# A change to a kernel

A Trainium2 kernel in Tile for eight cores. Each change is traced through the code before it is run; then its result is given, and at the end why.

## The inputs

From the reference program:

~~~python
D_MODEL = 2048
BATCH = 1
SEQ = 512
DEPTH = 1
MIX_W = D_MODEL
POOL_W = MIX_W // 4
POOL_WINDOWS = (2, 4, 8, 16)
POOL_GROUP = POOL_W // len(POOL_WINDOWS)
GLA_W = MIX_W // 4
GLA_HEADS = 4
GLA_DV = GLA_W // GLA_HEADS
GLA_DK = GLA_DV // 2
GLA_RANK = 16
GLA_GATE_NORM = 16.0
GLA_CHUNK = 64
NSA_W = MIX_W // 2
NSA_HEAD_DIM = 64
NSA_HEADS = NSA_W // NSA_HEAD_DIM
NSA_GROUPS = 4
NSA_KV_W = NSA_GROUPS * NSA_HEAD_DIM
CMP_BLOCK = 32
CMP_STRIDE = 16
CMP_HIDDEN = 256
SLC_BLOCK = 64
N_SELECT = 16
WINDOW = 512
NSA_QBLOCK = 32
FORCE_BONUS = 100.0
FFN_HIDDEN = -(-8 * D_MODEL // (3 * 256)) * 256
EPS = 1e-6
IN_SIZES = (
    POOL_W,
    GLA_HEADS * GLA_DK,
    GLA_HEADS * GLA_DK,
    GLA_W,
    GLA_W,
    GLA_RANK,
    NSA_W,
    NSA_KV_W, NSA_KV_W,
    NSA_KV_W, NSA_KV_W,
    NSA_KV_W, NSA_KV_W,
    NSA_HEADS * 3,
)
IN_W = sum(IN_SIZES)
kernel_name = 'hybrid_pool_gla_nsa_block'
_drawn_inputs = setup_float32
def setup_float32(seed: int = 0) -> dict:
    key = jax.random.key(0)
    ks = jax.random.split(key, 20)
    f32 = jnp.float32
    nrm = lambda k, shape, scale: jax.random.normal(k, shape, f32) * scale
    L, D = DEPTH, D_MODEL
    return {
        'x': nrm(ks[0], (BATCH, SEQ, D), 1.0),
        'c': nrm(ks[1], (BATCH, D), 1.0),
        'norm_mix_gain': 1.0 + nrm(ks[2], (L, D), 0.05),
        'norm_ffn_gain': 1.0 + nrm(ks[3], (L, D), 0.05),
        'w_mod': nrm(ks[4], (L, D, 6 * D), 0.5 * D ** -0.5),
        'b_mod': nrm(ks[5], (L, 6 * D), 0.02),
        'w_in': nrm(ks[6], (L, D, IN_W), D ** -0.5),
        'w_out': nrm(ks[7], (L, MIX_W, D), MIX_W ** -0.5),
        'pool_w': nrm(ks[8], (L, len(POOL_WINDOWS), POOL_GROUP, POOL_GROUP), POOL_GROUP ** -0.5),
        'pool_scale': 1.0 + nrm(ks[9], (L, POOL_W), 0.1),
        'gla_w_gk_up': nrm(ks[10], (L, GLA_RANK, GLA_HEADS * GLA_DK), GLA_RANK ** -0.5),
        'gla_b_gk': nrm(ks[11], (L, GLA_HEADS * GLA_DK), 0.02),
        'gla_norm_gain': 1.0 + nrm(ks[12], (L, GLA_DV), 0.05),
        'nsa_q_gain': 1.0 + nrm(ks[13], (L, NSA_HEAD_DIM), 0.05),
        'nsa_k_gain': 1.0 + nrm(ks[14], (L, 3, NSA_HEAD_DIM), 0.05),
        'nsa_cmp_pos': nrm(ks[15], (L, 2, CMP_BLOCK, NSA_HEAD_DIM), 0.02),
        'nsa_cmp_w1': nrm(ks[16], (L, 2, CMP_BLOCK * NSA_HEAD_DIM, CMP_HIDDEN), (CMP_BLOCK * NSA_HEAD_DIM) ** -0.5),
        'nsa_cmp_w2': nrm(ks[17], (L, 2, CMP_HIDDEN, NSA_HEAD_DIM), CMP_HIDDEN ** -0.5),
        'w_ffn_in': nrm(ks[18], (L, D, 2 * FFN_HIDDEN), D ** -0.5),
        'w_ffn_out': nrm(ks[19], (L, FFN_HIDDEN, D), FFN_HIDDEN ** -0.5),
    }
def setup_float32(seed=0):
    import zlib
    import numpy as np
    out = dict(_drawn_inputs(seed))
    spreads = {}
    factors = {'norm_mix_gain': 4.135,
     'norm_ffn_gain': 3.877,
     'pool_scale': 4.072,
     'gla_w_gk_up': 3.573,
     'gla_b_gk': 38.889,
     'gla_norm_gain': 8.0,
     'nsa_q_gain': 8.0,
     'nsa_k_gain': 8.0,
     'nsa_cmp_pos': 34.26}
    for name, (base, spread) in spreads.items():
        noise = np.random.default_rng([zlib.crc32(name.encode()), seed]).standard_normal(out[name].shape)
        drawn = base * np.exp(spread * noise) if base else spread * noise
        out[name] = jnp.asarray(drawn.astype(out[name].dtype))
    for name, factor in factors.items():
        out[name] = (out[name] * factor).astype(out[name].dtype)
    return out
def setup_inputs():
    return {k: jnp.asarray(v).astype(jnp.bfloat16) for k, v in setup_float32(0).items()}
~~~

## The kernel

This version passes the check below. Parts that the changes do not touch are left out, as marked.

~~~python
from contextlib import ExitStack
import ml_dtypes
import numpy as np
import concourse.bass as bass
import concourse.tile as tile
from concourse import mybir
BF = mybir.dt.bfloat16
F32 = mybir.dt.float32
ACT = mybir.ActivationFunctionType
ALU = mybir.AluOpType
AX = mybir.AxisListType
GROUPS = [list(range(8))]
NEG = -30000.0
EPS = 1e-6
ds = bass.ds
def input_shard_spec():
    ab = ("core_a", "core_b")
    all8 = ("core_a", "core_b", "hbm")
    return {
        "norm_mix_gain": (None, all8),
        "norm_ffn_gain": (None, all8),
        "w_out": (None, None, all8),
# ... lines 23 to 29 left out
def _tables():
    q = np.arange(128)
    ident = np.eye(128)
    mask_q = np.where(q[None, :] > q[:, None], NEG, 0.0)
    mask_k = mask_q.T.copy()
    blk = np.kron(np.eye(2), np.ones((64, 64)))
    j = np.arange(64)
    gmask = np.tile(np.where(j[:, None] <= j[None, :], 1.0, 0.0), (2, 1))
# ... lines 38 to 43 left out
    cmask_k[:32] = cm.T
    shared = np.concatenate([ident, mask_q, mask_k, blk, gmask, cmask_q, cmask_k], axis=1)
    krow = np.zeros((5, 544))
    krow[0] = 1.0
# ... lines 48 to 74 left out
def kernel(tc, ins, outs):
    with ExitStack() as ctx:
        _body(ctx, tc, tc.nc, ins, outs[0])
def _body(ctx, tc, nc, ins, out):
# ... lines 79 to 84 left out
    pid = nc.partition_id()
    grp = pid // 2
    par = pid % 2
    last_op = {}
    ordered = [False]
    def chain_on(engine, fn):
        def call(*args, **kw):
            i = fn(*args, **kw)
            if ordered[0] and engine in last_op:
                tc.add_manual_dep(
                    i.ins,
                    last_op[engine].ins.name,
                    mybir.DependencyInfo(mybir.DependencyClass.NoSync, mybir.DependencyReason.SCHED_ONLY),
                    reason="issue order",
                )
            last_op[engine] = i
            return i
        return call
    class Ordered:
        def __init__(self, engine, nm):
            self.engine, self.nm = engine, nm
        def __getattr__(self, name):
            return chain_on(self.nm, getattr(self.engine, name))
    act = chain_on("act", nc.scalar.activation)
    V = Ordered(nc.vector, "dve")
    G = nc.gpsimd
    PE = nc.tensor
    def sync_dep(later, earlier):
        tc.add_manual_dep(
            later.ins,
            earlier.ins.name,
            mybir.DependencyInfo(mybir.DependencyClass.Sync, mybir.DependencyReason.DATA),
            reason="issue order",
        )
    def after(later, earlier):
        tc.add_manual_dep(
            later.ins,
            earlier.ins.name,
            mybir.DependencyInfo(mybir.DependencyClass.NoSync, mybir.DependencyReason.SCHED_ONLY),
            reason="issue order",
        )
# ... lines 126 to 129 left out
    def psP(shape=(128, 512), dtype=F32):
        return psp.tile(list(shape), dtype, tag="pp", name="pp")
    def psG(shape=(128, 512), dtype=F32):
        return psg.tile(list(shape), dtype, tag="pg", name="pg")
    def psS(shape=(128, 512), dtype=F32):
        return pss.tile(list(shape), dtype, tag="ps", name="ps")
    last_pe = [None]
    strict = [False]
    def chained(i):
        if strict[0] and last_pe[0] is not None:
            after(i, last_pe[0])
        last_pe[0] = i
        return i
    def mm(*args, **kw):
        return chained(PE.matmul(*args, **kw))
    def tp(*args):
        return chained(PE.transpose(*args))
    def warm(n, psum=None):
        p = (psum or psP)()
        for _ in range(n):
            mm(p[:], lhsT=ident, rhs=shared[:, 0:512], start=True, stop=True)
    P = lambda shape, dt, name: persist.tile(shape, dt, name=name)
    shared = P([128, 1216], BF, "shared")
    ident = shared[:, 0:128]
    mask_q = shared[:, 128:256]
    mask_k = shared[:, 256:384]
    blk1 = shared[:, 384:512]
    gmask = shared[:, 512:576]
    cmask_q = shared[:, 576:704]
    cmask_k = shared[:, 704:1216]
# ... lines 160 to 181 left out
    rowA = row[:]
    prm = P([128, 16], F32, "prm")
    big = ctx.enter_context(tc.sbuf_pool(name="big", bufs=1))
    right = ExitStack()
    keep = ctx.enter_context(tc.sbuf_pool(name="keep", bufs=1, side="right"))
    proj = right.enter_context(tc.sbuf_pool(name="proj", bufs=1, side="right"))
    hT = proj.tile([128, 16, 512], BF, name="hT")
    wT = proj.tile([128, 16, 390], BF, name="wT")
    xo = proj.tile([128, 4, 256], BF, name="xo")
    wdp = ExitStack()
    wD = wdp.enter_context(tc.sbuf_pool(name="wd", bufs=1, side="right")).tile([128, 16, 592], BF, name="wD")
    wmA = keep.tile([128, 2, 16, 256], BF, name="wmA", tag="wma")
# ... lines 194 to 202 left out
    def send(dst, src, pattern):
        sem = next(sem_it)
        inc = c1.remote_dma_broadcast_einops(dst, src, remote_sem=sem, repeat=pattern)
        return lambda: c1.wait_inc(sem, inc, acquire=[dst])
    ep = persist
    x_sb = [big.tile([128, 2048], BF, name=f"x_sb{i}", offset=4096 * i) for i in range(4)]
    cc = ep.tile([128, 16], BF, name="cc")
    brow = ep.tile([8, 256], BF, name="brow")
    bcol = ep.tile([128, 2, 8], F32, name="bcol")
    sqj = [big.tile([128, 2048], BF, name=f"sqj{i}", offset=16384 + 4096 * i) for i in range(2)]
    ssx = ep.tile([128, 8], F32, name="ssx")
    modA = ep.tile([128, 8, 4], F32, name="modA")
    modc = ep.tile([128, 4], F32, name="modc")
    cs = ep.tile([128, 16], F32, name="cs")
    ct = ep.tile([128, 16], F32, name="ct")
# ... lines 218 to 224 left out
    def load_x(i):
        return nc.sync.dma_start(x_sb[i][:], ins["x"][0, i * 128 : (i + 1) * 128, :])
# ... lines 227 to 232 left out
    raw = keep.tile([128, 8], BF, name="raw")
    cw2 = keep.tile([128, 2, 2, 64], BF, name="cw2")
    gkup = keep.tile([128, 2, 64], BF, name="gkup")
    pw = keep.tile([128, 64], BF, name="pw")
    band = keep.tile([128, 3, 128], BF, name="band")
    posr = keep.tile([16, 2, 128], BF, name="posr")
# ... lines 239 to 244 left out
    G.dma_start(raw[0:64, 4:5], pcol(ins["gla_norm_gain"][:, :]))
    V.memset(prm[64:128, 2:3], 0.0)
    V.memset(prm[0:64, 8:9], 0.125)
    V.memset(prm[64:128, 8:9], 1.0)
    V.memset(prm[0:64, 9:10], 1.0 / 16)
    V.memset(prm[64:128, 9:10], -1.0 / 16)
    V.memset(eps_t[:], EPS)
    V.memset(one_t[:], 1.0)
    V.memset(ones_bf[:], 1.0)
    V.memset(zeros_bf[:], 0.0)
    V.memset(ones8[:], 1.0)
    V.tensor_copy(id32[:], ident)
    def log_sigmoid(dst, src, tmp):
        act(tmp, src, ACT.Abs)
        act(tmp, tmp, ACT.Exp, scale=-1.0)
        act(tmp, tmp, ACT.Ln, bias=one_t[0 : tmp.shape[0], :])
        V.scalar_tensor_tensor(dst, src, 0.0, tmp, op0=ALU.min, op1=ALU.subtract)
    log_sigmoid(cs[:], cc[:], ct[:])
    act(cs[:], cs[:], ACT.Exp)
    V.tensor_mul(csb[:], cs[:], cc[:])
    pb0 = psG((128, 2, 8), BF)
    for h in range(2):
        tp(pb0[:, h, :], brow[:, h * 128 : h * 128 + 128], ident[0:8, 0:8])
    V.tensor_copy(bcol[:], pb0[:])
    def x_stat(i):
        act(sqj[i % 2][:], x_sb[i][:], ACT.Square, accum_out=ssx[:, i : i + 1])
        act(ssx[:, 4 + i : 5 + i], ssx[:, i : i + 1], ACT.Ln, scale=1.0 / 2048, bias=eps_t[:])
        act(ssx[:, 4 + i : 5 + i], ssx[:, 4 + i : 5 + i], ACT.Exp, scale=-0.5)
    def x_scale(i):
        V.tensor_scalar(x_sb[i][:], x_sb[i][:], ssx[:, 4 + i : 5 + i], None, op0=ALU.mult)
    def x_half(i, hf, on_act=False):
        pt = (psS if hf else psP)((128, 8, 128), BF)
        for k in range(8):
            kk = hf * 8 + k
            tp(pt[:, k, :], x_sb[i][:, kk * 128 : (kk + 1) * 128], ident)
        dst = hT[:, hf * 8 : hf * 8 + 8, i * 128 : (i + 1) * 128]
        if on_act:
            act(dst, pt[:], ACT.Copy)
        else:
            V.tensor_copy(dst, pt[:])
    def x_modulate(t, ks, on_act=False):
        for k in ks:
            r, h = k // 2, k % 2
            v = hT[:, k, 256 * t : 256 * t + 256]
            if on_act:
                act(v, v, ACT.Identity, scale=modA[:, r, 2 + h : 3 + h], bias=modA[:, r, h : h + 1])
            else:
                V.tensor_scalar(v, v, modA[:, r, 2 + h : 3 + h], modA[:, r, h : h + 1], op0=ALU.mult, op1=ALU.add)
    strict[0] = ordered[0] = True
    x_stat(0)
    x_stat(1)
    pA = psG((128, 4))
    def mod_a(j):
        for h in range(2):
            for k in range(16):
                mm(pA[:, 2 * j + h : 2 * j + h + 1], lhsT=wmA[:, j, k, h * 128 : h * 128 + 128], rhs=csb[:, k : k + 1], start=(k == 0), stop=(k == 15))
    x_scale(0)
    x_half(0, 0)
    x_half(0, 1)
    mod_a(0)
    x_scale(1)
    x_half(1, 0)
    mod_a(1)
    V.tensor_tensor(modc.rearrange("p (j h) -> p j h", j=2), pA.rearrange("p (j h) -> p j h", j=2), bcol[:, :, 0:2].rearrange("p h j -> p j h"), op=ALU.add)
    V.scalar_tensor_tensor(modc[:, 2:4], modc[:, 2:4], 1.0, bcol[:, :, 6], op0=ALU.add, op1=ALU.mult)
    pr0 = psG((128, 128))
    tp(pr0[0:4, :], modc[:], id32[:])
    rowA_w = V.tensor_copy(rowA, pr0[0:4, :])
    got_a = send(gatA, rowA, "R q p -> S q R p")
    trig_a = c1.last_trigger
    x_half(1, 1)
    after(G.tensor_copy(prm[:, 3:4], raw[:, 3:4]), trig_a)
    got_a()
    after(G.dma_start(raw[64:128, 4:5], pcol(ins["pool_scale"][:, :])), trig_a)
    for r in range(2):
        after(G.dma_start(raw[64 * r : 64 * r + 64, 1:2], pcol(ins["nsa_k_gain"][0, r + 1 : r + 2, :])), trig_a)
        after(G.dma_start(raw[64 * r : 64 * r + 64, 0:1], pcol(ins["nsa_q_gain"][:, :])), trig_a)
    after(G.dma_start(raw[0:64, 2:3], pcol(ins["nsa_k_gain"][0, 0:1, :])), trig_a)
    after(G.dma_start(posr[:], ins["nsa_cmp_pos"][0].rearrange("v (j a) d -> j v (a d)", a=2)), trig_a)
    for kv in range(2):
        after(G.dma_start(cw2[:, kv], ins["nsa_cmp_w2"][0, kv].rearrange("(j p) h -> p j h", p=128)), trig_a)
    x_stat(2)
    x_stat(3)
    warm(2, psG)
    pm = psG((128, 8, 4))
    for r in range(8):
        tp(pm[:, r, :], gatA[:, r, :], id32[0:4, 0:4])
    V.tensor_copy(modA[:], pm[:])
    warm(4, psG)
    after(G.tensor_copy(prm[:, 0:2], raw[:, 0:2]), trig_a)
    after(G.tensor_copy(prm[0:64, 2:3], raw[0:64, 2:3]), trig_a)
    after(G.tensor_copy(prm[:, 4:5], raw[:, 4:5]), trig_a)
    G.tensor_scalar(prm[:, 0:1], prm[:, 0:1], 0.125, None, op0=ALU.mult)
    win = ins["w_in"][0].rearrange("(k p) n -> p k n", p=128)
    def wcol(dst, off, w, eng=nc.sync):
        return eng.dma_start(dst, win[:, :, ds(off, w)])
    cols = [
        (wD[:, :, 512:576], 1536 + pid * 64, 64),
        (wD[:, :, 576:592], 2048, 16),
        (wD[:, :, 384:448], 512 + grp * 64, 64),
        (wD[:, :, 448:512], 768 + grp * 64, 64),
        (wD[:, :, 256:320], 3088 + grp * 64, 64),
        (wD[:, :, 320:384], 3344 + grp * 64, 64),
        (wD[:, :, 128:192], 3600 + grp * 64, 64),
        (wD[:, :, 192:256], 4112 + grp * 64, 64),
        (wD[:, :, 0:128], 2064 + pid * 128, 128),
        (wT[:, :, 134:198], 1024 + pid * 64, 64),
        (wT[:, :, 198:262], 1088 + grp * 128 - par * 64, 64),
        (wT[:, :, 262:390], grp * 128, 128),
        (wT[:, :, 0:64], 3856 + grp * 64, 64),
        (wT[:, :, 64:128], 4368 + grp * 64, 64),
        (wT[:, :, 128:134], 4624 + pid * 6, 6),
    ]
    loads = [wcol(*c) for c in cols]
    sync_dep(loads[0], rowA_w)
    for a, b in zip([first[-1]] + loads, loads):
        after(b, a)
    cw1 = keep.tile([128, 2, 16, 256], BF, name="cw1", tag="wma")
    for kv in range(2):
        after(nc.sync.dma_start(cw1[:, kv], ins["nsa_cmp_w1"][0, kv].rearrange("(j p) h -> p j h", p=128)), loads[-1])
    wo = ins["w_out"][0]
    def load_wmb(j):
        nc.sync.dma_start(wmB[j], wmod[:, :, j + 2, ds(pid * 256, 256)])
    load_wmb(0)
    load_wmb(1)
    after(nc.sync.dma_start(wout[:, :, 0, :], wo[1024:2048].rearrange("(r p) n -> p r n", p=128)), loads[-1])
    after(nc.sync.dma_start(wout[0:64, :, 1, :], wo[512:1024].rearrange("(r p) n -> p r n", p=64)), loads[-1])
    after(nc.sync.dma_start(wout[64:128, :, 1, :], wo[0:512].rearrange("(r p) n -> p r n", p=64)), loads[-1])
    bmB = bcol
    wk = ExitStack()
    wp = wk.enter_context(tc.sbuf_pool(name="wp", bufs=1))
    W = lambda shape, dt, name, **kw: wp.tile(shape, dt, name=name, **kw)
    kaug = W([69, 1056], BF, "kaug")
    qaug = W([69, 3, 2, 512], BF, "qaug")
    after(G.dma_start(kaug[64:69, :], t_kr[:, :]), trig_a)
    after(G.dma_start(qaug[64:69], t_qr.rearrange("c r (b h t) -> c r b h t", b=3, h=2)[ds(pid, 1)].rearrange("o r b h t -> (o r) b h t")), trig_a)
    def proj_d(c0, w):
        p = psP()
        for k in range(16):
            mm(p[0:w, :], lhsT=wD[:, k, c0 : c0 + w], rhs=hT[:, k, :], start=(k == 0), stop=(k == 15))
        return p
    def proj_half(p, c0, w, t, ks=range(16)):
        cols = slice(256 * t, 256 * t + 256)
        for k in ks:
            mm(p[0:w, cols], lhsT=wD[:, k, c0 : c0 + w], rhs=hT[:, k, cols], start=(k == 0), stop=(k == 15))
    pgl, pqk = psP(), psP()
    x_modulate(0, range(4))
    x_scale(2)
    x_modulate(0, range(12, 16), True)
    x_modulate(0, range(4, 8))
    x_half(2, 0, True)
    x_half(2, 1)
    x_scale(3)
    proj_half(pgl, 512, 80, 0, range(8))
    x_modulate(0, range(8, 12))
    x_half(3, 0)
    x_half(3, 1, True)
    proj_half(pgl, 512, 80, 0, range(8, 16))
    proj_half(pqk, 384, 128, 0)
    for k in range(16):
        x_modulate(1, [k], k % 3 == 2)
    proj_half(pgl, 512, 80, 1)
    proj_half(pqk, 384, 128, 1)
    strict[0] = ordered[0] = False
    lowT = W([128, 512], BF, "lowT", tag="lt")
    glr = big.tile([64, 512], F32, name="glr", offset=40448)
    V.tensor_copy(lowT[64:80, :], pgl[64:80, :])
    V.tensor_copy(glr[:], pgl[0:64, :])
    pz = psG()
    mm(pz[:], lhsT=gkup[64:80].rearrange("p a b -> p (a b)"), rhs=lowT[64:80, :], start=True, stop=True)
    zz = W([128, 512], F32, "zz")
    ftmp = big.tile([128, 512], F32, name="ftmp", offset=42496)
    gsl = big.tile([64, 512], F32, name="gsl", offset=38400)
    V.tensor_scalar(zz[:], pz[:], prm[:, 3:4], None, op0=ALU.add)
    log_sigmoid(zz[:], zz[:], ftmp[:])
    vkv = W([128, 4, 2, 65], BF, "vkv")
    gvu = W([128, 4, 256], BF, "gvu")
    gatesr = W([128, 4, 6], F32, "gatesr")
    G.memset(vkv[:, :, :, 64:65], 1.0)
    rst = W([128, 512], BF, "rst")
    G.memset(rst[:], 1.0)
    G.memset(rst.rearrange("p (c t) -> p c t", t=64)[:, :, 0:1], 0.0)
    bcs = big.tile([128, 512], F32, name="bcs", offset=32768)
    V.tensor_tensor_scan(bcs[:], rst[:], zz[:], 0.0, op0=ALU.mult, op1=ALU.add)
    bv = bcs.rearrange("p (c t) -> p c t", t=64)
    dif = zz.rearrange("p (c t) -> p c t", t=64)
    V.tensor_tensor(dif, bv, bv[:, :, 31:32].to_broadcast([128, 8, 64]), op=ALU.subtract)
    V.tensor_scalar(zz[:], zz[:], 1280.0, -1280.0, op0=ALU.min, op1=ALU.max)
    act(zz[:], zz[:], ACT.Exp, scale=prm[:, 9:10])
    qk = W([128, 512], BF, "qk")
    V.scalar_tensor_tensor(qk[:], pqk[:], prm[:, 8:9], zz[:], op0=ALU.mult, op1=ALU.mult)
    kt0 = W([64, 512], BF, "kt0")
    V.tensor_copy(kt0[:], qk[64:128, :])
    alp = W([64, 8], F32, "alp")
    V.tensor_tensor(alp[:, 0:7], bv[0:64, 0:7, 63], bv[0:64, 0:7, 31], op=ALU.subtract)
    V.tensor_tensor(alp[:, 0:7], alp[:, 0:7], bv[0:64, 1:8, 31], op=ALU.add)
    act(alp[:, 0:7], alp[:, 0:7], ACT.Exp, scale=1.0 / 16)
    qh = W([64, 7, 64], BF, "qh")
    V.tensor_tensor(qh[:], qk[0:64, 64:512].rearrange("p (c t) -> p c t", t=64), alp[:, 0:7].unsqueeze(2).to_broadcast([64, 7, 64]), op=ALU.mult)
    def head_norm(p):
        sq = W([128, 512], BF, "sqo", bufs=2)
        act(sq[:], p[:], ACT.Square)
        p2 = psS()
        mm(p2[:], lhsT=blk1, rhs=sq[:], start=True, stop=True)
        r = W([128, 512], F32, "rr", bufs=2)
        act(r[:], p2[:], ACT.Ln, scale=1.0 / 64, bias=eps_t[:])
        act(r[:], r[:], ACT.Exp, scale=-0.5)
        return r
    att = ExitStack()
    pc = proj_d(256, 128)
    pk = proj_d(128, 128)
    pk_end = last_pe[0]
    ppos = psS((128, 2, 16), BF)
    for kv in range(2):
        after(tp(ppos[:, kv, :], posr[:, kv, :], ident[0:16, 0:16]), pk_end)
    posT = W([128, 2, 16], BF, "posT")
    V.tensor_copy(posT[:], ppos[:])
    bks = []
    for kv in range(2):
        sl = slice(64 * kv, 64 * kv + 64)
        two = big.tile([128, 512], BF, name=f"two{kv}", offset=24576 + 1024 * kv)
        V.memset(two[64:128, 511:512], 0.0)
        act(two[0:64, :], pc[sl, :], ACT.Copy)
        V.tensor_copy(two[64:128, 0:511], pc[sl, 1:512])
        bk = big.tile([128, 16, 31], BF, name=f"bk{kv}", offset=26624 + 1024 * kv)
        tv = two.rearrange("p (n j r) -> p r j n", j=8, r=2)[:, 0]
        for hf in range(2):
            V.tensor_tensor(bk[:, 8 * hf : 8 * hf + 8, :], tv[:, :, hf : hf + 31], posT[:, kv, 8 * hf : 8 * hf + 8].unsqueeze(2).to_broadcast([128, 8, 31]), op=ALU.add)
        bks.append(bk)
    r = head_norm(pk)
    for b in range(2):
        sl = slice(64 * b, 64 * b + 64)
        V.scalar_tensor_tensor(kaug[0:64, 32 + 512 * b : 544 + 512 * b], pk[sl, :], prm[sl, 1:2], r[sl, :], op0=ALU.mult, op1=ALU.mult)
    pq = proj_d(0, 128)
    r = head_norm(pq)
    for h in range(2):
        sl = slice(64 * h, 64 * h + 64)
        V.scalar_tensor_tensor(qaug[0:64, 0, h, :], pq[sl, :], prm[sl, 0:1], r[sl, :], op0=ALU.mult, op1=ALU.mult)
        for b in (1, 2):
            G.tensor_copy(qaug[0:64, b, h, :], qaug[0:64, 0, h, :])
    log_sigmoid(gsl[:], glr[:], ftmp[0:64, :])
    act(gsl[:], gsl[:], ACT.Exp)
    G.tensor_mul(gsl[:], gsl[:], glr[:])
    G.dma_start(xo[:], ins["x"][0].rearrange("(i p) d -> p i d", p=128)[:, :, ds(pid * 256, 256)])
    wdp.close()
    lp = att.enter_context(tc.sbuf_pool(name="att", bufs=1, reuse_waits="tile"))
    L = lambda shape, dt, name, **kw: lp.tile(shape, dt, name=name, **kw)
    tok_p = {}
    def tok(i, lo=0, hi=16):
        if lo == 0:
            tok_p[i] = psP()
        p = tok_p[i]
        for k in range(lo, hi):
            mm(p[:, 0:390], lhsT=hT[:, k, i * 128 : (i + 1) * 128], rhs=wT[:, k, :], start=(k == 0), stop=(k == 15))
        if hi < 16:
            return
        act(vkv[:, i, :, 0:64], p[:, 0:128].rearrange("p (b d) -> p b d", b=2), ACT.Copy)
        V.tensor_copy(gatesr[:, i, :], p[:, 128:134])
        V.tensor_copy(gvu[:, i, :], p[:, 134:390])
    def mod_b(j):
        pB = psG((128, 2))
        for h in range(2):
            for k in range(16):
                mm(pB[:, h : h + 1], lhsT=wmB[j][:, k, h * 128 : h * 128 + 128], rhs=csb[:, k : k + 1], start=(k == 0), stop=(k == 15))
        return V.tensor_tensor(modv[:, 2 * j : 2 * j + 2], pB[:], bmB[:, :, 2 + j], op=ALU.add)
    mx = W([128, 2, 3, 2, 2], BF, "mx")
    PT = [{}, {}]
    def pass1(t, b):
        q0 = 256 * t
        if b == 0:
            s = psS((128, 2, 2, 32))
            for h in range(2):
                for i in range(2):
                    qs = qaug[:, 0, h, q0 + 128 * i : q0 + 128 * i + 128]
                    mm(s[:, h, i, :], lhsT=qs, rhs=kaug[:, 0:32], start=True, stop=False)
                    mm(s[:, h, i, :], lhsT=ident, rhs=cmask_q[:, (2 * t + i) * 32 : (2 * t + i) * 32 + 32], start=False, stop=True)
            mf = W([128, 2, 2], F32, "mf", bufs=2)
            V.tensor_reduce(mf[:], s[:], axis=AX.X, op=ALU.max)
            V.tensor_scalar(mx[:, t, 0], mf[:], -15000.0, -1.0, op0=ALU.max, op1=ALU.mult)
        else:
            k0 = 32 + 512 * (b - 1)
            for h in range(2):
                for i in range(2):
                    n = 128 * (2 * t + i + 1)
                    s = psS()
                    qs = qaug[:, b, h, q0 + 128 * i : q0 + 128 * i + 128]
                    mm(s[:, 0:n], lhsT=qs, rhs=kaug[:, k0 : k0 + n], start=True, stop=False)
                    mm(s[:, n - 128 : n], lhsT=ident, rhs=mask_q, start=False, stop=True)
                    V.tensor_reduce(mx[:, t, b, h, i : i + 1], s[:, 0:n], axis=AX.X, op=ALU.max, negate=True)
    def mrow(t, b):
        q0 = 256 * t
        pmx = psS((128, 2, 2, 128))
        for h in range(2):
            for i in range(2):
                mm(pmx[64:65, h, i, :], lhsT=mx[:, t, b, h, i : i + 1], rhs=ident, start=True, stop=True)
        act(qaug[64:65, b, :, q0 : q0 + 256], pmx[64:65].rearrange("p h i q -> p h (i q)"), ACT.Copy)
    def pass2(t, b, heads=(0, 1)):
        q0 = 256 * t
        if b == 0:
            s = psP((128, 2, 256))
            for h in range(2):
                mm(s[0:32, h, :], lhsT=kaug[:, 0:32], rhs=qaug[:, 0, h, q0 : q0 + 256], start=True, stop=False)
                mm(s[0:32, h, :], lhsT=ident[:, 0:32], rhs=cmask_k[:, q0 : q0 + 256], start=False, stop=True)
            pp = L([32, 2, 256], BF, "ppc", bufs=2)
            act(pp[:], s[0:32], ACT.Exp)
            PT[t][0] = pp
            return
        k0 = 32 + 512 * (b - 1)
        for h in heads:
            for g in range(t + 1):
                s = psP()
                c0 = 0
                for k in (2 * g, 2 * g + 1):
                    lo = max(128 * k, q0)
                    n = q0 + 256 - lo
                    diag = 128 * k >= q0
                    mm(s[:, c0 : c0 + n], lhsT=kaug[:, k0 + 128 * k : k0 + 128 * k + 128], rhs=qaug[:, b, h, lo : lo + n], start=True, stop=not diag)
                    if diag:
                        mm(s[:, c0 : c0 + 128], lhsT=ident, rhs=mask_k, start=False, stop=True)
                    PT[t][b, h, k] = (c0, lo)
                    c0 += n
                pp = L([128, c0], BF, f"pp{t}{b}{h}{g}")
                act(pp[:], s[:, 0:c0], ACT.Exp)
                for k in (2 * g, 2 * g + 1):
                    PT[t][b, h, k] = (pp, *PT[t][b, h, k])
    def pv(i):
        t = i // 2
        q0 = 256 * t
        o = psS((128, 6, 65))
        for h in range(2):
            mm(o[:, 3 * h, :], lhsT=PT[t][0][:, h, i * 128 - q0 : i * 128 - q0 + 128], rhs=vcmp[:], start=True, stop=True)
        for h in range(2):
            for b in (1, 2):
                for k in range(i + 1):
                    pp, c0, lo = PT[t][b, h, k]
                    c = c0 + i * 128 - lo
                    mm(o[:, 3 * h + b, :], lhsT=pp[:, c : c + 128], rhs=vkv[:, k, b - 1, :], start=(k == 0), stop=(k == i))
        dn = L([128, 6], F32, "dn", bufs=2)
        V.tensor_scalar(dn[:], o[:, :, 64], 1e-30, None, op0=ALU.max)
        V.reciprocal(dn[:], dn[:])
        V.tensor_mul(dn[:], dn[:], gates[:, i, :])
        ob = L([128, 3, 2, 64], BF, "ob", bufs=4)
        V.tensor_tensor(ob.rearrange("p b h d -> p h b d"), o[:, :, 0:64].rearrange("p (h b) d -> p h b d", b=3), dn.rearrange("p (h b) -> p h b", b=3).unsqueeze(3).to_broadcast([128, 2, 3, 64]), op=ALU.mult)
        return ob
    def turn(i, ob):
        t = i // 2
        pt = psG((128, 128))
        for b in range(3):
            mm(pt[:], lhsT=ob[:, b].rearrange("p h d -> p (h d)"), rhs=ident, start=(b == 0), stop=(b == 2))
        act(mixN[t][:, (i % 2) * 128 : (i % 2) * 128 + 128], pt[:], ACT.Copy)
    def send_n(t):
        return send(mallN[t][:], mixN[t][:], "R p f -> S p R f")
    R = [None, None]
    po_t = {}
    sqs = {}
    def out_shared(t):
        q0 = 256 * t
        p = po_t[t] = [(psS if t else psP)((128, 256)) for _ in range(2)]
        for m in range(2):
            for r_ in range(8):
                mm(p[m][:], lhsT=wout[:, r_, 1, m * 128 : m * 128 + 128], rhs=mallG[t][:, r_, :], start=(r_ == 0), stop=False)
    def out_own(t):
        q0 = 256 * t
        p = po_t[t]
        sq = W([128, 512], BF, "sqo", bufs=2).rearrange("p (a q) -> p a q", a=2)
        for m in range(2):
            for r_ in range(8):
                mm(p[m][:], lhsT=wout[:, r_, 0, m * 128 : m * 128 + 128], rhs=mallN[t][:, r_, :], start=False, stop=(r_ == 7))
            V.scalar_tensor_tensor(x1[:, m, q0 : q0 + 256], p[m][:], modv[:, m : m + 1], xown[:, m, q0 : q0 + 256], op0=ALU.mult, op1=ALU.add)
            V.tensor_scalar(y[t][:, m, 0:256], x1[:, m, q0 : q0 + 256], modv[:, 4 + m : 5 + m], None, op0=ALU.mult)
        sqs[t] = sq
        for m in range(2):
# ... lines 617 to 620 left out
    def row_sums(t):
        p2 = psG((128, 256))
        for m in range(2):
            mm(p2[0:1, :], lhsT=ones_bf[:, 0:1], rhs=sqs[t][:, m, :], start=(m == 0), stop=(m == 1))
        act(ssr[t][:], p2[0:1, :], ACT.Copy)
        return send(ssg[t][:], ssr[t][:], "R o f -> S (R o) f")
    def rstd(t):
        pR = psG((128, 256))
        mm(pR[:], lhsT=ones8[:], rhs=ssg[t][:], start=True, stop=True)
        R[t] = lw.tile([128, 256], F32, name=f"R{t}")
        act(R[t][:], pR[:], ACT.Ln, scale=1.0 / 2048, bias=eps_t[:])
        act(R[t][:], R[t][:], ACT.Exp, scale=-0.5)
    osb = zz
    dT = W([128, 512], BF, "dT", tag="lt")
    wst = big.tile([64, 7, 128], F32, name="wst", offset=34816)
    wsb = W([64, 7, 128], BF, "wsb")
    def gla_u(i):
        for r_ in range(2):
            c = 2 * i + r_
            if c == 7:
                break
            b0 = 64 * r_
            u = psG((128, 128))
            mm(u[0:64, :], lhsT=ktm[b0 : b0 + 64, i, :], rhs=gvu[b0 : b0 + 64, i, 0:128], start=True, stop=True)
            if c == 0:
                V.tensor_copy(wst[:, 0, :], u[0:64, :])
            else:
                V.scalar_tensor_tensor(wst[:, c, :], wst[:, c - 1, :], alp[:, c - 1 : c], u[0:64, :], op0=ALU.mult, op1=ALU.add)
            act(wsb[:, c, :], wst[:, c, :], ACT.Copy)
    def gla_o(i):
        p = psG((128, 2, 128))
        mm(p[:, 0, :], lhsT=gvu[:, i, 0:128], rhs=at[:, i, :], start=True, stop=False)
        for c in (2 * i, 2 * i + 1):
            if c:
                mm(p[:, 0, 64 * (c % 2) : 64 * (c % 2) + 64], lhsT=wsb[:, c - 1, :], rhs=qh[:, c - 1, :], start=False, stop=(c % 2 == 1))
        mm(p[:, 1, :], lhsT=gvu[:, i, 128:256], rhs=band[:, 0 if i == 0 else 1, :], start=True, stop=(i == 0))
        if i:
            mm(p[:, 1, :], lhsT=gvu[:, i - 1, 128:256], rhs=band[:, 2, :], start=False, stop=True)
        sl = slice(i * 128, i * 128 + 128)
        act(osb[:, sl], p[:, 0, :], ACT.Copy)
        V.tensor_copy(dT[:, sl], p[:, 1, :])
    def gla_sq(t):
        sqo = W([128, 512], BF, "sqo", bufs=2)
        act(sqo[:, 0:256], osb[:, 256 * t : 256 * t + 256], ACT.Square)
        return sqo
    def gla_end(t, sqo):
        sl = slice(256 * t, 256 * t + 256)
        pr = psG((128, 2, 256))
        mm(pr[:, 0, :], lhsT=ones_bf[:], rhs=sqo[:, 0:256], start=True, stop=True)
        mm(pr[64:128, 1, :], lhsT=pw[:], rhs=dT[:, sl], start=True, stop=True)
        rr = W([128, 512], F32, "rr", bufs=2)
        act(rr[0:64, 0:256], pr[0:64, 0, :], ACT.Ln, scale=1.0 / 128, bias=eps_t[0:64, :])
        act(rr[0:64, 0:256], rr[0:64, 0:256], ACT.Exp, scale=-0.5)
        V.tensor_scalar(mixG[t][64:128, :], pr[64:128, 1, :], prm[64:128, 4:5], None, op0=ALU.mult)
        return rr
    def gla_fin(t, rr):
        sl = slice(256 * t, 256 * t + 256)
        V.tensor_mul(gsl[:, sl], gsl[:, sl], rr[0:64, 0:256])
        V.scalar_tensor_tensor(mixG[t][0:64, :], osb[0:64, sl], prm[0:64, 4:5], gsl[:, sl], op0=ALU.mult, op1=ALU.mult)
    gates = W([128, 4, 6], F32, "gates")
    gtmp = W([128, 4, 6], F32, "gtmp")
    def gate(t):
        sl = slice(2 * t, 2 * t + 2)
        log_sigmoid(gates[:, sl, :], gatesr[:, sl, :], gtmp[:, sl, :])
        act(gates[:, sl, :], gates[:, sl, :], ACT.Exp)
        if t == 0:
            for h in range(2):
                V.memset(gates[0:31, 0, 3 * h : 3 * h + 1], 0.0)
    def send_gl(t):
        return send(mallG[t][:], mixG[t][:], "R p f -> S p R f")
    strict[0] = ordered[0] = True
    filled = [0]
    def idle(n):
        i, k = divmod(filled[0], 16)
        assert k
        for _ in range(n):
            mm(tok_p[i + 1][:, 0:390], lhsT=zeros_bf[:], rhs=wT[:, 0, :], start=False, stop=False)
    def fill(n):
        while n > 0 and filled[0] < 48:
            i, k = divmod(filled[0], 16)
            take = min(n, 16 - k)
            tok(i + 1, k, k + take)
            filled[0] += take
            n -= take
    tok(0)
    ph = psS((128, 4, 32))
    for kv in range(2):
        for hf in range(2):
            for j in range(16):
                mm(ph[:, kv * 2 + hf, 0:31], lhsT=cw1[:, kv, j, hf * 128 : hf * 128 + 128], rhs=bks[kv][:, j, :], start=(j == 0), stop=(j == 15))
    hid = W([128, 4, 32], F32, "hid")
    htmp = W([128, 4, 32], F32, "htmp")
    hls = W([128, 4, 32], F32, "hls")
    hsb = W([128, 4, 32], BF, "hsb")
    c31 = slice(0, 31)
    V.tensor_copy(hid[:, :, c31], ph[:, :, c31])
    log_sigmoid(hls[:, :, c31], hid[:, :, c31], htmp[:, :, c31])
    act(hls[:, :, c31], hls[:, :, c31], ACT.Exp)
    V.tensor_mul(hsb[:, :, c31], hls[:, :, c31], hid[:, :, c31])
    pass1(0, 1)
    fill(2)
    pkv = psS((128, 2, 64))
    for kv in range(2):
        for hf in range(2):
            mm(pkv[0:31, kv, :], lhsT=hsb[:, kv * 2 + hf, c31], rhs=cw2[:, kv, hf, :], start=(hf == 0), stop=(hf == 1))
    vcmp = W([32, 65], BF, "vcmp")
    kcn = W([32, 64], BF, "kcn")
    ssc = W([32, 2], F32, "ssc")
    G.memset(vcmp[:], 0.0)
    G.memset(kcn[:], 0.0)
    V.tensor_copy(vcmp[0:31, 0:64], pkv[0:31, 1, :])
    G.memset(vcmp[:, 64:65], 1.0)
    act(htmp[0:31, 0:2, :].rearrange("p a b -> p (a b)"), pkv[0:31, 0, :], ACT.Square, accum_out=ssc[0:31, 0:1])
    act(ssc[0:31, 1:2], ssc[0:31, 0:1], ACT.Ln, scale=1.0 / 64, bias=eps_t[0:31, :])
    act(ssc[0:31, 1:2], ssc[0:31, 1:2], ACT.Exp, scale=-0.5)
    V.tensor_scalar(kcn[0:31, :], pkv[0:31, 0, :], ssc[0:31, 1:2], None, op0=ALU.mult)
    fill(2)
    mod_b(0)
    load_wmb(2)
    f1 = ins["w_ffn_in"][0].rearrange("(k p) n -> p k n", p=128)
    wfa = big.tile([128, 16, 256], BF, name="wfa", offset=0)
    wfb = big.tile([128, 16, 384], BF, name="wfb", offset=8192)
    wfg = big.tile([128, 16, 384], BF, name="wfg", offset=20480)
    flow = []
    def paced(dst, src):
        flow.append(nc.sync.dma_start(dst, src))
        if len(flow) > 2:
            sync_dep(flow[-1], flow[-3])
    def load_f1(dst, off, w):
        for hf in range(2):
            ks = slice(8 * hf, 8 * hf + 8)
            paced(dst[:, ks], f1[:, ks, ds(pid * 704 + off, w)])
    load_f1(wfa, 64, 256)
    fill(2)
    pass1(0, 2)
    fill(2)
    ptk = psG((128, 4, 64), BF)
    for i in range(4):
        tp(ptk[:, i, :], kt0[:, i * 128 : (i + 1) * 128], ident[0:64, 0:64])
    ktm = W([128, 4, 64], BF, "ktm")
    V.tensor_copy(ktm[:], ptk[:])
    pa = psG((128, 4, 64))
    for c in range(8):
        b0 = 64 * (c % 2)
        mm(pa[b0 : b0 + 64, c // 2, :], lhsT=kt0[:, c * 64 : c * 64 + 64], rhs=qk[0:64, c * 64 : c * 64 + 64], start=True, stop=True)
    at = W([128, 4, 128], BF, "at")
    G.memset(at[:], 0.0)
    for r_ in range(2):
        sl = slice(64 * r_, 64 * r_ + 64)
        V.tensor_tensor(at[sl, :, sl], pa[sl], gmask[sl].unsqueeze(1).to_broadcast([64, 4, 64]), op=ALU.mult)
    fill(3)
    ptc = psS((128, 32), BF)
    tp(ptc[0:64, :], kcn[:], ident[0:32, 0:32])
    V.tensor_scalar(kaug[0:64, 0:32], ptc[0:64, :], prm[0:64, 2:3], None, op0=ALU.mult)
    fill(2)
    mrow(0, 1)
    fill(2)
    pass1(0, 0)
    fill(2)
    gla_u(0)
    fill(2)
    mrow(0, 2)
    fill(2)
    gla_o(0)
    mod_b(1)
    load_wmb(3)
    fill(2)
    mrow(0, 0)
    pass2(0, 1)
    gate(0)
    fill(2)
    idle(1)
    gla_u(1)
    pass2(0, 2)
    idle(4)
    mod_b(2)
    fill(2)
    pass2(0, 0)
    idle(1)
    fill(2)
    gla_o(1)
    idle(1)
    fill(3)
    mod_end = mod_b(3)
    V.scalar_tensor_tensor(modv[:, 4:6], modv[:, 4:6], 1.0, bmB[:, :, 7], op0=ALU.add, op1=ALU.mult)
    o0 = pv(0)
    fill(1)
    rr0 = gla_end(0, gla_sq(0))
    o1 = pv(1)
    gla_fin(0, rr0)
    wg0 = send_gl(0)
    fill(4)
    turn(0, o0)
    fill(2)
    turn(1, o1)
    wn0 = send_n(0)
    trig_n0 = c1.last_trigger
    sync_dep(trig_n0, mod_end)
    ordered[0] = False
    fill(48)
    pt = psS((128, 2, 512), BF)
    for i in range(4):
        for a in range(2):
            tp(pt[:, a, i * 128 : (i + 1) * 128], xo[:, i, a * 128 : (a + 1) * 128], ident)
    V.tensor_copy(xown[:], pt[:])
    right.close()
    lw = ctx.enter_context(tc.sbuf_pool(name="lw", bufs=1, side="right", reuse_waits="tile"))
    wf2 = lw.tile([128, 6, 2048], BF, name="wf2")
    hh = [lw.tile([128, 6, 256], BF, name="hh0")]
    G.memset(wf2[64:128, 5, :], 0.0)
    G.memset(hh[0][64:128, 5, :], 0.0)
    load_f1(wfb[:, :, 64:384], 5632, 320)
    paced(wfb[:, :, 0:64], f1[:, :, ds(pid * 704, 64)])
    wfg_first = len(flow)
    load_f1(wfg, 320, 384)
    sync_dep(flow[wfg_first], trig_n0)
    def w1(m, k, g):
        if m == 5:
            return wfb[:, k, 0:128]
        if m < 2:
            c0 = 128 * m + 128 * g
            return (wfa, wfb)[g][:, k, c0 : c0 + 128]
        return (wfg, wfu)[g][:, k, 128 * m - 256 : 128 * m - 128]
    tail_rows = keep.tile([128, 4096], F32, name="tail_rows", tag="wma")
    x1t = tail_rows[:, 0:1024].rearrange("p (i d) -> p i d", i=4)
    gfB = tail_rows[:, 1024:1280]
    gfx = tail_rows[:, 1280:1536].rearrange("p (a d) -> p a d", a=2)
    for a in range(2):
        G.tensor_copy(gfx[:, a, :], modv[:, 6 + a : 7 + a].to_broadcast([128, 128]))
    def gate_rows():
        pgf = psP((128, 256))
        for a in range(2):
            mm(pgf[:, a * 128 : a * 128 + 128], lhsT=gfx[:, a, :], rhs=id32[:], start=True, stop=True)
        act(gfB, pgf[:], ACT.Copy)
    def resid(i):
        px = psG((128, 256))
        for a in range(2):
            tp(px[:, 128 * a : 128 * a + 128], x1[:, a, i * 128 : i * 128 + 128], id32[:])
        V.tensor_copy(x1t[:, i, :], px[:])
    bias = lw.tile([128, 12], F32, name="bias")
# ... lines 861 to 877 left out
    def ffn_mm(t, m):
        for _ in ffn_steps(t, m):
            pass
    def ffn_in(t, ms):
        for m in ms:
# ... lines 883 to 885 left out
            tg = lw.tile([128, 2, 256], F32, name="tg", bufs=2)
            gs = len(pg) if m < 5 else 1
            for g in range(gs):
                if t == 0:
                    V.tensor_copy(bias[:, 2 * m + g : 2 * m + g + 1], pg[g][:, 256:257])
                    V.tensor_tensor(tg[:, g, :], pg[g][:, 0:256], R[t][:], op=ALU.mult)
                elif gs == 1:
                    V.tensor_tensor(tg[:, 0, :], pg[0], R[t][:], op=ALU.mult)
            if m < 5:
                if t:
                    V.tensor_tensor(tg[:], p[:], R[t][:].unsqueeze(1).to_broadcast([128, 2, 256]), op=ALU.mult)
                act(tg[:, 0, :], tg[:, 0, :], ACT.Silu, bias=bias[:, 2 * m : 2 * m + 1])
                V.scalar_tensor_tensor(hh[t][:, m, :], tg[:, 1, :], bias[:, 2 * m + 1 : 2 * m + 2], tg[:, 0, :], op0=ALU.add, op1=ALU.mult)
            else:
                act(tg[0:64, 1, :], tg[64:128, 0, :], ACT.Identity, bias=bias[64:128, 10:11])
# ... lines 901 to 904 left out
    out_shared(0)
    pass1(1, 1)
    wn0()
    wy0 = out_own(0)
    gla_u(2)
    gate_rows()
    warm(2)
    mrow(1, 1)
    pass1(1, 0)
    gla_o(2)
    resid(0)
    warm(1)
    gla_u(3)
    pass1(1, 2)
    wy0()
    m0, m1 = ffn_steps(0, 0), ffn_steps(0, 1)
    next(m0)
    next(m0)
    pass2(1, 1, (0,))
    ws0 = row_sums(0)
    next(m0, None)
    mrow(1, 0)
    gate(1)
    pass2(1, 1, (1,))
    gla_o(3)
    sq1 = gla_sq(1)
    next(m1)
    next(m1)
    mrow(1, 2)
    wfu = big.tile([128, 16, 384], BF, name="wfu", offset=32768)
    load_f1(wfu, 5952, 384)
    for k in range(5):
        paced(wf2[:, k, :], f2[64 + 128 * k : 192 + 128 * k])
    paced(wf2[0:64, 5, :], f2[0:64])
    ordered[0] = True
    rr1 = gla_end(1, sq1)
    pass2(1, 2, (0,))
    gla_fin(1, rr1)
    wg1 = send_gl(1)
    ws0()
    next(m1, None)
    pass2(1, 2, (1,))
    rstd(0)
    pass2(1, 0)
    resid(1)
    ordered[0] = False
# ... lines 951 to 976 left out
    F = lambda shape, dt, name, **kw: fp.tile(shape, dt, name=name, **kw)
    rs = [fr.tile([128, 8, 256], BF, name=f"rs{i}") for i in range(4)]
# ... lines 979 to 983 left out
    def ffn_out(i):
        t, j = i // 2, i % 2
        for a in range(4):
            p = psP()
            for k in range(6):
                mm(p[:], lhsT=hh[t][:, k, j * 128 : j * 128 + 128], rhs=wf2[:, k, a * 512 : a * 512 + 512], start=(k == 0), stop=(k == 5))
            if a % 2:
                act(part[i][:, a * 512 : a * 512 + 512], p[:], ACT.Copy)
            else:
                V.tensor_copy(part[i][:, a * 512 : a * 512 + 512], p[:])
    c2 = None
    def open_tail():
        nonlocal c2
        c2 = ctx.enter_context(
            tc.collective(
                replica_groups=GROUPS,
                shared_outs=[a[:] for a in rs + fall],
                sems=8,
                stream="tail",
            )
        )
    def scatter(i):
        inc = c2.remote_dma_broadcast_einops(rs[i][:], part[i].rearrange("p (s d) -> p s d", s=8), remote_sem=c2.sems[i], rearrange="R p S d -> S p R d")
        c2.wait_inc(c2.sems[i], inc, acquire=[rs[i][:]])
        p = psG((128, 256))
        for r_ in range(8):
            mm(p[:], lhsT=ident, rhs=rs[i][:, r_, :], start=(r_ == 0), stop=(r_ == 7))
        tmp = F([128, 256], F32, "ftm", bufs=2)
        V.tensor_mul(tmp[:], p[:], gfB)
        return V.tensor_add(fin[i][:], tmp[:], x1t[:, i, :])
    def collect(i):
        inc = c2.remote_dma_broadcast_einops(fall[i][:], fin[i][:], remote_sem=c2.sems[4 + i], repeat="R p d -> S p R d")
        c2.wait_inc(c2.sems[4 + i], inc, acquire=[fall[i][:]])
        return c2.last_trigger
    def store(i):
        return nc.sync.dma_start(out[0, i * 128 : (i + 1) * 128, :], fall[i].rearrange("p r d -> p (r d)"))
# ... lines 1020 to 1041 left out
~~~

## The check

Each version is built for the chip and then run in the instruction-level simulator with its race detector on. The run must end, and the outputs must be finite and agree with the reference within bounds. A version can fail by a data race, a semaphore race, a deadlock, NaN or inf, wrong values, a read of memory that it has not written, or a refusal by the build. The simulator fills memory that was never written with NaN and refuses most reads of bytes that still belong to an earlier tile. Tile gives a tile its slot at its first write; tiles of one tag take their slots in the order in which the code first writes them, while other ready work may be reordered; a deadlock over slots is found when the kernel is built. The race detector takes semaphore waits and drains, with what follows from them, as order. Queue order serves between TensorE's matmuls and transposes, except in the row-tile case below; on another engine it does not order a compute instruction's write after an earlier compute instruction's read, whatever the distance. It also counts as data races, when nothing orders them, two engines on one PSUM bank and 32-partition quadrant, reads included; two matmuls from different row tiles of one tiling mode into one bank and quadrant; and two Pool instructions in which different Q7 cores both read or both write the same 16 partitions, the cores being counted from each operand's start partition. A wait on an engine's compute instruction covers its earlier compute instructions. Most reads of SBUF or PSUM bytes last written under another tensor's name are refused, padding included.

## Change 1, to the kernel above

~~~diff
--- before.py
+++ after.py
@@ -343,11 +343,11 @@
         (wD[:, :, 576:592], 2048, 16),
         (wD[:, :, 384:448], 512 + grp * 64, 64),
         (wD[:, :, 448:512], 768 + grp * 64, 64),
-        (wD[:, :, 256:320], 3088 + grp * 64, 64),
-        (wD[:, :, 320:384], 3344 + grp * 64, 64),
         (wD[:, :, 128:192], 3600 + grp * 64, 64),
         (wD[:, :, 192:256], 4112 + grp * 64, 64),
         (wD[:, :, 0:128], 2064 + pid * 128, 128),
+        (wD[:, :, 256:320], 3088 + grp * 64, 64),
+        (wD[:, :, 320:384], 3344 + grp * 64, 64),
         (wT[:, :, 134:198], 1024 + pid * 64, 64),
         (wT[:, :, 198:262], 1088 + grp * 128 - par * 64, 64),
         (wT[:, :, 262:390], grp * 128, 128),
@@ -451,8 +451,20 @@
         act(r[:], r[:], ACT.Exp, scale=-0.5)
         return r
     att = ExitStack()
+    pk = proj_d(128, 128)
+    pq = proj_d(0, 128)
+    r = head_norm(pk)
+    for b in range(2):
+        sl = slice(64 * b, 64 * b + 64)
+        V.scalar_tensor_tensor(kaug[0:64, 32 + 512 * b : 544 + 512 * b], pk[sl, :], prm[sl, 1:2], r[sl, :], op0=ALU.mult, op1=ALU.mult)
+    r = head_norm(pq)
+    for h in range(2):
+        sl = slice(64 * h, 64 * h + 64)
+        V.scalar_tensor_tensor(qaug[0:64, 0, h, :], pq[sl, :], prm[sl, 0:1], r[sl, :], op0=ALU.mult, op1=ALU.mult)
+    for b in (1, 2):
+        for h in range(2):
+            G.tensor_copy(qaug[0:64, b, h, :], qaug[0:64, 0, h, :])
     pc = proj_d(256, 128)
-    pk = proj_d(128, 128)
     pk_end = last_pe[0]
     ppos = psS((128, 2, 16), BF)
     for kv in range(2):
@@ -471,17 +483,6 @@
         for hf in range(2):
             V.tensor_tensor(bk[:, 8 * hf : 8 * hf + 8, :], tv[:, :, hf : hf + 31], posT[:, kv, 8 * hf : 8 * hf + 8].unsqueeze(2).to_broadcast([128, 8, 31]), op=ALU.add)
         bks.append(bk)
-    r = head_norm(pk)
-    for b in range(2):
-        sl = slice(64 * b, 64 * b + 64)
-        V.scalar_tensor_tensor(kaug[0:64, 32 + 512 * b : 544 + 512 * b], pk[sl, :], prm[sl, 1:2], r[sl, :], op0=ALU.mult, op1=ALU.mult)
-    pq = proj_d(0, 128)
-    r = head_norm(pq)
-    for h in range(2):
-        sl = slice(64 * h, 64 * h + 64)
-        V.scalar_tensor_tensor(qaug[0:64, 0, h, :], pq[sl, :], prm[sl, 0:1], r[sl, :], op0=ALU.mult, op1=ALU.mult)
-        for b in (1, 2):
-            G.tensor_copy(qaug[0:64, b, h, :], qaug[0:64, 0, h, :])
     log_sigmoid(gsl[:], glr[:], ftmp[0:64, :])
     act(gsl[:], gsl[:], ACT.Exp)
     G.tensor_mul(gsl[:], gsl[:], glr[:])
@@ -702,7 +703,24 @@
             tok(i + 1, k, k + take)
             filled[0] += take
             n -= take
-    tok(0)
+    tok(0, 0, 8)
+    pass1(0, 1)
+    ptk = psG((128, 4, 64), BF)
+    for i in range(4):
+        tp(ptk[:, i, :], kt0[:, i * 128 : (i + 1) * 128], ident[0:64, 0:64])
+    ktm = W([128, 4, 64], BF, "ktm")
+    V.tensor_copy(ktm[:], ptk[:])
+    pa = psG((128, 4, 64))
+    for c in range(8):
+        b0 = 64 * (c % 2)
+        mm(pa[b0 : b0 + 64, c // 2, :], lhsT=kt0[:, c * 64 : c * 64 + 64], rhs=qk[0:64, c * 64 : c * 64 + 64], start=True, stop=True)
+    at = W([128, 4, 128], BF, "at")
+    G.memset(at[:], 0.0)
+    for r_ in range(2):
+        sl = slice(64 * r_, 64 * r_ + 64)
+        V.tensor_tensor(at[sl, :, sl], pa[sl], gmask[sl].unsqueeze(1).to_broadcast([64, 4, 64]), op=ALU.mult)
+    tok(0, 8)
+    pass1(0, 2)
     ph = psS((128, 4, 32))
     for kv in range(2):
         for hf in range(2):
@@ -717,8 +735,12 @@
     log_sigmoid(hls[:, :, c31], hid[:, :, c31], htmp[:, :, c31])
     act(hls[:, :, c31], hls[:, :, c31], ACT.Exp)
     V.tensor_mul(hsb[:, :, c31], hls[:, :, c31], hid[:, :, c31])
-    pass1(0, 1)
     fill(2)
+    mrow(0, 1)
+    gla_u(0)
+    fill(2)
+    mrow(0, 2)
+    fill(3)
     pkv = psS((128, 2, 64))
     for kv in range(2):
         for hf in range(2):
@@ -751,56 +773,29 @@
             ks = slice(8 * hf, 8 * hf + 8)
             paced(dst[:, ks], f1[:, ks, ds(pid * 704 + off, w)])
     load_f1(wfa, 64, 256)
+    gla_o(0)
     fill(2)
-    pass1(0, 2)
+    pass2(0, 1)
+    gate(0)
     fill(2)
-    ptk = psG((128, 4, 64), BF)
-    for i in range(4):
-        tp(ptk[:, i, :], kt0[:, i * 128 : (i + 1) * 128], ident[0:64, 0:64])
-    ktm = W([128, 4, 64], BF, "ktm")
-    V.tensor_copy(ktm[:], ptk[:])
-    pa = psG((128, 4, 64))
-    for c in range(8):
-        b0 = 64 * (c % 2)
-        mm(pa[b0 : b0 + 64, c // 2, :], lhsT=kt0[:, c * 64 : c * 64 + 64], rhs=qk[0:64, c * 64 : c * 64 + 64], start=True, stop=True)
-    at = W([128, 4, 128], BF, "at")
-    G.memset(at[:], 0.0)
-    for r_ in range(2):
-        sl = slice(64 * r_, 64 * r_ + 64)
-        V.tensor_tensor(at[sl, :, sl], pa[sl], gmask[sl].unsqueeze(1).to_broadcast([64, 4, 64]), op=ALU.mult)
-    fill(3)
     ptc = psS((128, 32), BF)
     tp(ptc[0:64, :], kcn[:], ident[0:32, 0:32])
     V.tensor_scalar(kaug[0:64, 0:32], ptc[0:64, :], prm[0:64, 2:3], None, op0=ALU.mult)
     fill(2)
-    mrow(0, 1)
-    fill(2)
     pass1(0, 0)
-    fill(2)
-    gla_u(0)
-    fill(2)
-    mrow(0, 2)
-    fill(2)
-    gla_o(0)
+    gla_u(1)
+    fill(3)
     mod_b(1)
     load_wmb(3)
+    mrow(0, 0)
     fill(2)
-    mrow(0, 0)
-    pass2(0, 1)
-    gate(0)
+    pass2(0, 2)
     fill(2)
-    idle(1)
-    gla_u(1)
-    pass2(0, 2)
-    idle(4)
     mod_b(2)
+    gla_o(1)
     fill(2)
     pass2(0, 0)
-    idle(1)
-    fill(2)
-    gla_o(1)
-    idle(1)
-    fill(3)
+    fill(5)
     mod_end = mod_b(3)
     V.scalar_tensor_tensor(modv[:, 4:6], modv[:, 4:6], 1.0, bmB[:, :, 7], op0=ALU.add, op1=ALU.mult)
     o0 = pv(0)
~~~

### Trace

1. Hunks in order.
   - `cols`: the DMAs for `wD[:, :, 256:384]` move behind those for `wD[:, :, 0:256]`; same destinations and source offsets.
   - Projections: `pk`, `pq`, both `head_norm` calls, and the `kaug`/`qaug` writes move ahead of `pc`. `pk_end` is now `pc`'s last matmul. Tags `pp`, `ps`, `sqo`, `rr`.
   - `tok(0)` is split into `tok(0, 0, 8)` and `tok(0, 8)`. Between them come `pass1(0, 1)`, `ptk`/`ktm`, `pa`/`at` (tag `pg`); `pass1(0, 2)` follows.
   - After `hsb`: `mrow(0, 1)`, `gla_u(0)`, `fill(2)`, `mrow(0, 2)`, `fill(3)` enter.
   - Last hunk: `gla_o(0)`, `pass2(0, 1)`, `gate(0)`, `gla_u(1)`, `gla_o(1)`, `mod_b` and the fills are reordered; all four `idle` calls go.

2. `cols`. The chain `for a, b in zip([first[-1]] + loads, loads)` is built by position, and `sync_dep(loads[0], rowA_w)` still names the 512:576 load. `loads[-1]` is still the `wT[:, :, 128:134]` load. The column ranges are disjoint and together cover 0:592. `proj_d(128, 128)` reads columns 128:256, both written by the moved entries' neighbours. Nothing reads a column that no DMA fills. Closed.

3. Projections. `head_norm(pk)` reads `p[:]`, all 128 rows, written by `mm(p[0:w, :])` with w = 128. `kaug[0:64, 32 + 512 * b : 544 + 512 * b]` covers columns 32:1056 for b = 0, 1. The `G.tensor_copy` for b = 1, 2 copies `qaug[0:64, 0, h, :]`, and both h are written in the loop just above. GpSimd works SBUF to SBUF there, which is legal. `sqo` and `rr` have two buffers for two calls in this part. Each result `r` is consumed before the next `head_norm`.
   Does the order of first writes on tag `pp` form a cycle? Order: `pgl`, `pqk`, `pk`, `pq`, `pc`. The readers of `pgl` and `pqk` (`lowT`, `glr`, `qk`) stand earlier in the code and need only `psG`. The order flag is off here, and `pk`'s readers need nothing from `pc`. The pool's buffer count is in lines left out, but none of `pk`, `pq` and `pc` waits on a later tile of the tag. No cycle appears.

4. The split `tok(0)`. `tok(0, 0, 8)`: `lo == 0`, so `tok_p[0] = psP()`; k runs 0..7 with `start=(k == 0)` true once; `hi < 16` returns. `tok(0, 8)`: k runs 8..15 with no start, `stop` at 15, then the copies to `vkv[:, 0]`, `gatesr[:, 0]` and `gvu[:, 0]`. Between the halves only `psS` and `psG` tiles are taken, so the open accumulation's bank is not shared. `pass1(0, 1)` reads `kaug[:, 32:...]` and `qaug[:, 1, ...]`, both written in step 3, plus rows 64:69 from the DMAs. Row 64 of `qaug` comes from `t_qr` until `mrow` overwrites it, and `mrow(0, 1)` still follows `pass1(0, 1)` in the code.
   `ptk` reads `kt0`, and `pa` reads `kt0` and `qk[0:64]`; both are computed long before. In `pa`, rows b0 = 0 and 64 alternate over disjoint quadrants. Each matmul there is a complete group, so a later `first_mm` breaks no open sum. Closed.

5. `mrow` and `gla_u(0)`. `mrow(0, 1)` reads `mx[:, 0, 1]`, four columns written by `pass1(0, 1)`. `mrow(0, 2)` reads `mx[:, 0, 2]`, from `pass1(0, 2)`. `gla_u(0)` reads `ktm[.., 0, :]` and `gvu[.., 0, 0:128]`, the latter written by `tok(0, 8)`; `alp[:, 0:1]` is ready too. All producers stand earlier.

6. Progress of `filled[0]`. `fill` maps the count onto `tok(i + 1, k, k + take)`, and token tile 1 is copied out only when the count reaches 16. New order:
   - `fill(2)` after `hsb`: 2.
   - `fill(2)` after `gla_u(0)`: 4.
   - `fill(3)` after `mrow(0, 2)`: 7.
   - `fill(2)` after `kcn`: 9.
   - `gla_o(0)`, `fill(2)`: 11.
   - `pass2(0, 1)`, `gate(0)` at 11.
   - `fill(2)`: 13.
   - `ptc`, `fill(2)`: 15.
   - `pass1(0, 0)`, `gla_u(1)` at 15.
   - `fill(3)`: 18, and here token tile 1 is copied out.

   The old order for comparison: 2, 4, 6, 8, 11, 13, 15, 17, 19, 21, 23, then `gate(0)` at 23. Tile 1 was complete there.

7. Does `gate(0)` need token tile 1? `sl = slice(2 * t, 2 * t + 2)` with t = 0 is 0:2. `log_sigmoid(gates[:, sl, :], gatesr[:, sl, :], gtmp[:, sl, :])` begins with `act(tmp, src, ACT.Abs)`, which reads `gatesr[:, 0:2, :]`. The only writer of `gatesr[:, 1, :]` is `V.tensor_copy(gatesr[:, i, :], p[:, 128:134])` in `tok` with i = 1, reached past `if hi < 16: return`. At count 11 the last call was `tok(1, 9, 11)`, so hi = 11 returned early. No memset of `gatesr` is printed, and the tile has its own default tag with one buffer. Columns 6:12 of each partition are therefore read before any write. Dependencies follow program order, so the later copy becomes a write after this read and cannot come to its rescue. The Abs is unconditional, on every core.

8. `gla_u(1)` at 15. It reads `gvu[b0 : b0 + 64, 1, 0:128]` for c = 2 and 3, also written only by the end of `tok(1)`. The last call was `tok(1, 13, 15)`, one k short. This is a second read of unwritten bytes; it would put garbage into `wst[:, 2]`, `wsb` and all later chunks.

9. Remaining places. `gla_o(1)` stands at count 22, past 16. `pass2(0, 0)` follows `mrow(0, 0)` and `pass1(0, 0)`, as it must. `ptc` follows `kcn`. `mod_b(1)` reads `wmB[1]`, loaded earlier, and `load_wmb(3)` follows it. No `idle` call is left in the printed lines, so its assert is moot. `pv(1)` stands at count 30, so `vkv[:, 1]` exists. It multiplies by `gates[:, 1, :]`, which `gate(0)` computed from the unwritten columns, so the damage would reach `ob`, `mixN[0]` and the output.

10. Weighing. Two reads certain on every schedule precede their only writes: `gatesr[:, 1, :]` in `gate(0)`, then `gvu[:, 1, 0:128]` in `gla_u(1)`. The first is met earlier, on the chained ScalarE order. The bytes were never written under that tile's name, so the fault is a read of unwritten memory. No earlier fault was found in the order or slots. The forecast is a failure by an uninitialised read in `gate(0)`.

Verdict before the run: it reads memory that it has not written, or goes out of bounds (chance of passing: 3 in 100).

### Result

The version read memory that it had not written, or went out of bounds.

~~~text
concourse.bass_interp.WorkerFailure: Worker process crashed during simulation: 1 (exit code 1), 2 (exit code 1), 3 (exit code 1), 4 (exit code 1), 5 (exit code 1), 6 (exit code 1), 7 (exit code 1), 8 (exit code 1)
Worker 1 raised RuntimeError: Attempt to read data for sbuf tensor gatesr_568 (id: 72) accessed memory that's partially uninitialized
(The other workers' errors are in this exception's `raised`, and on stderr.)
~~~

## Trying a fix

Step 7 found this fault: the message's sbuf tensor `gatesr_568`, reported by worker 1, is `gatesr`, read by `gate(0)` at count 11. Step 8 is the same slip in `gvu`. Both readers need the `fill(3)` that reaches 18 ahead of them, so both move behind it.

~~~diff
--- before.py
+++ after.py
@@ -777,5 +777,4 @@
     fill(2)
     pass2(0, 1)
-    gate(0)
     fill(2)
     ptc = psS((128, 32), BF)
@@ -784,6 +783,7 @@
     fill(2)
     pass1(0, 0)
+    fill(3)
+    gate(0)
     gla_u(1)
-    fill(3)
     mod_b(1)
     load_wmb(3)
~~~

`fill(3)` takes the count from 15 to 18, so `tok(1, 15, 16)` copies out `gatesr`, `gvu` and `vkv` for tile 1 before `gate(0)` and `gla_u(1)`. `gla_o(1)` and `pv(0)` still follow. No count or tile size changes. The remaining risk is a slot cycle or a race in the reordered chains that the first read hid; the printed first writes and readers show none. Chance of passing: 88 in 100.

The patched version passed the check.

The run confirms that both moved readers pass once they stand behind `fill(3)`; the patched version was not run on a chip. The patch cures the fault. No run tested the move of `gla_u(1)` alone, so its part rests on the code. Given up: the early place of `gate(0)` between `pass2(0, 1)` and `ptc`, and the fill between `gla_u(1)` and `mod_b(1)`. The printed code shows no further place to mend.

## Why change 1 failed

The rule comes from the code and the message: Tile tracks dependencies in program order, so a writer placed later cannot feed an earlier read. Before the change `gate(0)` stood at 23 and `gla_u(1)` behind it, both past 16, and that protected them.

A chip would be harmed too (not run). `gates[:, 1, :]` is computed once, from whatever bytes SBUF holds, and `pv(1)` multiplies by it.

The trace in hindsight. The forecast was right. Step 7 decided it, on the count from step 6, and both hold when recounted.

Step 8's second fault is real by the code, but the message does not reach it. The patched version mends it in the same patch.

Step 3's closing on tag `pp` was made without the buffer count, which is in left-out lines. The patched version keeps that projection order and passes, which settles the doubt for the build.

To carry over. When a schedule change moves consumers among calls that advance a split producer by a counter, recount the counter at each consumer and compare it with the count at which the producer writes its results out, for every index in the slice the consumer reads.
